# A change to a kernel

A Trainium2 kernel in raw Bass. Each change is traced through the code before it is run; then its result is given, and at the end why.

## The inputs

From the reference program:

~~~python
D_MODEL = 1024
BATCH = 1
SEQ = 256
DEPTH = 2
ROPE_THETA = 10000.0
NORM_EPS = 1e-6
QBLK = 128
NEG = -1e30
A_HEADS = 6
A_HEAD_DIM = 64
A_CONFIGS = ((128, 1), (512, 4), (2048, 16))
B_HEADS = 6
B_NOPE = 64
B_ROPE = 32
B_V = 64
B_Q_LORA = 384
B_KV_LORA = 128
C_HEADS = 4
C_QK = 32
C_V = 2 * C_QK
C_SUBLN_EPS = 1e-5
A_WIDTH = A_HEADS * A_HEAD_DIM
B_WIDTH = B_HEADS * B_V
C_WIDTH = C_HEADS * C_V
MIX_WIDTH = A_WIDTH + B_WIDTH + C_WIDTH
IN_SPLITS = (A_WIDTH, A_WIDTH, A_WIDTH,
             B_Q_LORA, B_KV_LORA, B_ROPE,
             C_HEADS * 2 * C_QK, C_HEADS * 2 * C_QK, C_WIDTH)
IN_COLS = int(sum(IN_SPLITS))
D_FF = 4 * D_MODEL
DEPTH_2 = 4
N_MIXERS = 3
N_RET = len(range(0, DEPTH_2, N_MIXERS))
N_CF = len(range(1, DEPTH_2, N_MIXERS))
N_SC = len(range(2, DEPTH_2, N_MIXERS))
RET_HEADS = 4
RET_DK = D_MODEL // RET_HEADS
RET_VDIM = 2 * D_MODEL
RET_DV = RET_VDIM // RET_HEADS
RET_CHUNK = 128
RET_IN = 2 * D_MODEL + 2 * RET_VDIM
ROPE_BASE = 10000.0
def setup_inputs(seed=0):
    out = dict(first_inputs(seed))
    for name, value in second_inputs(seed + 1).items():
        if name != "x":
            out[name + "_2"] = value
    return out
def setup_inputs(seed=0):
    import zlib
    import numpy as np
    out = dict(_drawn_inputs(seed))
    spreads = {}
    factors = {'mla_q_norm_g': 7.759,
     'mla_kv_norm_g': 3.167,
     'cf_b_pw1_2': 6.71,
     'cf_b_dw_2': 3.241,
     'cf_ln_b_2': 7.594,
     'cf_b_pw2_2': 4.181}
    for name, (base, spread) in spreads.items():
        noise = np.random.default_rng([zlib.crc32(name.encode()), seed]).standard_normal(out[name].shape)
        drawn = base * np.exp(spread * noise) if base else spread * noise
        out[name] = jnp.asarray(drawn.astype(out[name].dtype))
    for name, factor in factors.items():
        out[name] = (out[name] * factor).astype(out[name].dtype)
    return out
~~~

## The kernel

This version passes the check below. Parts that the changes do not touch are left out, as marked.

~~~python
from contextlib import ExitStack
import math
import concourse.bass as bass
from concourse import mybir
F32 = mybir.dt.float32
F32R = mybir.dt.float32r
I32 = mybir.dt.int32
ALU = mybir.AluOpType
ACT = mybir.ActivationFunctionType
AX = mybir.AxisListType
P = 128
D = 1024
S = 256
NT = S // P
KC = D // P
FF = 4 * D
# ... lines 17 to 29 left out
GROUPS = (2, 3, 0, 1, 4)
UQ, UKV, LAST_A, LAST_B = 8, 10, 9, 11
RH, RDK, RDV = 4, 256, 512
CFK, SCK = 31, 3
# ... lines 34 to 40 stand in the diff
ROWS = {}
_n = 0
for _name, _count in (("ln1", 2), ("ln2", 2), ("norm", 16), ("gn", 4), ("bpw1", 2), ("wdw", CFK), ("bdw", 1),
                      ("lng", 1), ("lnb", 1), ("wconv", SCK), ("qn", 2), ("kvn", 2)):
    ROWS[_name] = _n
    _n += _count
N_ROWS = _n
ROWS_AT = [N_ROWS if c == 0 else ROWS["kvn"] if c < BQ // P else ROWS["qn"] for c in range(KC)]
TWO_PI_PARTS = (6.28125, 0.00193500518798828125, 3.0199159795e-07)
PI_BELOW = 3.1415925
SECTIONS = ([("attn", 0), ("mlp1", 0), ("attn", 1), ("mlpf", 1)]
            + [(k, i) for i, m in enumerate(("ret", "cf", "sc", "ret")) for k in (m, "mlp2")])
TILES = {"attn": 16, "mlp1": 32, "mlpf": 32, "mlp2": 32, "ret": 32, "cf": 12, "sc": 16}
# ... lines 54 to 62 left out
ALL = "attn mlp1 mlpf mlp2 ret cf sc"
# ... lines 64 to 67 left out
        self.kind, self.layer = SECTIONS[index]
        self.index = index
# ... lines 70 to 75 left out
class Stage:
    def __init__(self, sem, incs):
        self.sem = sem
        self.base = [sum(incs.get(k, 0) for k, _ in SECTIONS[:i]) for i in range(len(SECTIONS) + 1)]
    def at(self, sec, n):
        v = n + self.base[sec.index]
        return max(v, 0) if isinstance(v, int) else v
class Chain:
    def __init__(self, eng, sem):
        self.eng, self.sem, self.n = eng, sem, 0
    def mark(self, ins):
        ins.then_inc(self.sem, 1)
        self.n += 1
        return self.n
    def link(self, ins):
        self.eng.wait_ge(self.sem, self.mark(ins))
N_TILES = sum(TILES[k] for k, _ in SECTIONS)
def build(nc, a, out):
    ctx = ExitStack()
    with ctx:
        def sb(name, shape, dt=F32):
            return ctx.enter_context(nc.sbuf_tensor(name, shape, dt))
        def sem(name):
            return ctx.enter_context(nc.semaphore(name))
        w_raw = sb("w_raw", [P, RING, TW])
        w_hi = sb("w_hi", [P, RING, TW], F32R)
        w_lo = sb("w_lo", [P, RING, TW], F32R)
        x = sb("x_res", [P, NT, D])
        xT = sb("xT", [P, KC, 2, S], F32R)
        xT_h, xT_l = xT[:, :, 0, :], xT[:, :, 1, :]
        u_h = sb("u_h", [P, 2, 2, S], F32R)
        u_l = sb("u_l", [P, 2, 2, S], F32R)
        arena = sb("arena", [P, 16384])
        ident = sb("ident", [P, P])
        rope = sb("rope", [P, NT, 96])
        masks = sb("masks", [P, 2, 384])
        gcol = sb("gcol", [P, KC, N_ROWS])
        row = sb("row", [P, D])
        cs = sb("cs", [P, NT, 2, 128])
        lam_rows = sb("lam_rows", [P, DEPTH1, 4 * CQ])
# ... lines 116 to 121 stand in the diff
            v = arena[:, start:start + n]
            if len(shape) == 2:
                return v.rearrange("p (a b) -> p a b", a=shape[0])
            if len(shape) == 3:
                return v.rearrange("p (a b c) -> p a b c", a=shape[0], b=shape[1])
            return v
# ... lines 128 to 137 left out
        mixed = region(8000, NT, D)
        qkT = region(10048, 2, 512)
        sm = region(11072, 2, 384)
        pT = region(11840, 2, 384)
        rope_a, rope_b = region(12608, 768), region(13376, 768)
# ... lines 143 to 150 stand in the diff
        rg = region(12288, NT, 2048)
        rST = region(0, RH, 384)
        rD = region(1536, RH, 384)
        ry = region(8192, NT, 2048)
# ... lines 155 to 172 stand in the diff
        sy = region(5760, 2, 2, S)
        ss, ms, rstd, r2 = st[:, 0:2], st[:, 2:4], st[:, 4:6], st[:, 6:8]
        pss, pms, prs = st[:, 76:80], st[:, 10:12], st[:, 12:14]
# ... lines 176 to 181 left out
        mv = sb("mv", [P, RH * NT, 2])
        gvar, grs, gshift = sb("gvar", [P, 8]), sb("grs", [P, 8]), sb("gshift", [P, 8])
        bns = sb("bns", [P, 4, 6])
        mhalf = sb("mhalf", [P, 8])
# ... lines 186 to 194 left out
        rstd_ready = Stage(sem("rstd_ready"), times(2, "attn ret cf sc"))
# ... lines 196 to 201 left out
        wu_sb = Stage(sem("wu_sb"), times(2, "cf sc"))
        uT_ready = Stage(sem("uT_ready"), times(2, MLP + " cf sc"))
        evac_a = Stage(sem("evac_a"), {"attn": 5, "ret": 12})
        evac_v = Stage(sem("evac_v"), {"attn": 5, "ret": 8})
        feed_T = Stage(sem("feed_T"), {"attn": 4, "ret": 8, "cf": 4})
        feed_hi = Stage(sem("feed_hi"), {**times(16, MLP), "attn": 4, "ret": 8, "cf": 4, "sc": 4})
        feed_lo = Stage(sem("feed_lo"), {**times(16, MLP), "attn": 4, "ret": 8, "cf": 4, "sc": 4})
# ... lines 209 to 224 left out
        rope_done = Stage(sem("rope_done"), {"attn": 1, "ret": 4})
# ... lines 226 to 238 left out
        qk_T = Stage(sem("qk_T"), {"ret": 8})
        qk_a = Stage(sem("qk_a"), {"ret": 4})
        qk_v = Stage(sem("qk_v"), {"ret": 4})
        decay_in = Stage(sem("decay_in"), {"ret": 16})
# ... lines 243 to 260 stand in the diff
        gates_sb = Stage(sem("gates_sb"), {"sc": 8})
        z_done = Stage(sem("z_done"), {"sc": 4})
        y_ready = Stage(sem("y_ready"), {"sc": 4})
# ... lines 264 to 269 left out
        vec_step, pool_step, act_step = sem("vec_step"), sem("pool_step"), sem("act_step")
        stored = sem("stored")
        sections = [Section(i) for i in range(len(SECTIONS))]
        pairs = [(sections[i - 1] if i else None, sec) for i, sec in enumerate(sections)]
        def gain(name, index, c):
            r = ROWS[name] + index
            return gcol[:, c, r:r + 1]
        def xT_bank(c, t):
# ... lines 278 to 283 stand in the diff
            if m < AH:
                return (pr[:, :, QA + m * AD:QA + (m + 1) * AD], pr[:, :, KA + m * AD:KA + (m + 1) * AD],
                        pr[:, :, VA + m * AD:VA + (m + 1) * AD], AD, AD ** -0.5, 0)
# ... lines 287 to 300 left out
        def row_load(name, src, n=D):
            r = ROWS[name]
            return rows[r:r + src.shape[0], 0:n], src, rows_in
        gn = a["ret_gn_g_2"].rearrange("l (h n) -> (l h) n", n=D)
# ... lines 305 to 310 left out
        def tiles_of(sec):
# ... lines 312 to 347 left out
            elif sec.kind == "sc":
                w = a["sc_w_in_2"][0].rearrange("(c p) n -> p c n", p=P)
                outs = list(down_tiles(a["sc_w_out_2"][0], D))
                for n in range(16):
                    if n in SC_OUT:
                        yield outs[SC_OUT.index(n)]
                    else:
                        j = max(i for i in range(4) if SC_UP[i] <= n)
                        c = (n - SC_UP[j]) * D + j * 256
# ... lines 357 to 362 left out
        def _(sp):
            def load(sec, c, view):
                slot = sec.slot(c)
                sp.wait_ge(lo_ready[slot], sec.fill(c))
                n = view.shape[1] * view.shape[2]
                dst = w_raw[:, slot, 0:n].rearrange("p (c n) -> p c n", c=view.shape[1])
                sp.dma_start(dst, view).then_inc(raw_in[slot], 16)
            for dst, src, s in (*row_loads[6:],
                                (lam_rows[:].rearrange("p l n -> p (l n)"), a["diff_lambda"].rearrange("(o l) a b -> o (l a b)", o=1).to_broadcast([P, DEPTH1 * 4 * CQ]), lam_in),
# ... lines 372 to 380 stand in the diff
                sp.dma_start(out[0, t * P:(t + 1) * P, :], x[:, t, :]).then_inc(stored, 16)
            sp.wait_ge(stored, 16 * NT)
        @block.tensor
        def _(pe):
# ... lines 385 to 388 left out
            def three(dst, lh, ll, rh, rl, start, stop):
                pe.matmul(dst, lh, rh, start=start, stop=False)
                pe.matmul(dst, lh, rl, start=False, stop=False)
                return pe.matmul(dst, ll, rh, start=False, stop=stop)
            def feed_x(prev, sec, t):
                src = xn if sec.kind in ("cf", "sc") else x
                if t == 1:
                    pe.wait_ge(xT_lo.sem, xT_lo.at(sec, KC))
                for h in range(2):
                    if sec.kind in ("cf", "sc"):
                        pe.wait_ge(xn_ready.sem, xn_ready.at(sec, t + 1))
                    elif prev is not None:
# ... lines 401 to 440 left out
            def turn_ups(sec, t, src, ready):
                ready()
                for j in range(2):
                    for c in range(2):
                        at = (2 * j + c) * P
                        ins = pe.transpose(ps[:, 4 + j, c * S + t * P:c * S + (t + 1) * P], src[:, t, at:at + P], ident[:])
                    if t == 1:
                        ins.then_inc(uT_ready.sem, 1)
# ... lines 449 to 457 left out
            def up(sec, bank, c, between=None):
                slot = tile_ready(sec, c)
                for f in range(2):
                    if f == 1 and between:
                        between()
                    for kc in range(KC):
                        wsl = slice(kc * 256 + f * P, kc * 256 + (f + 1) * P)
                        ins = three(ps[:, bank, f * S:(f + 1) * S], w_hi[:, slot, wsl], w_lo[:, slot, wsl],
                                    xT_h[:, kc, :], xT_l[:, kc, :], kc == 0, kc == KC - 1)
                ins.then_inc(used[slot], 1)
# ... lines 468 to 526 left out
            def mlp(prev, sec, then):
                first_ups(prev, sec)
                turn_ups(sec, 0, usq, lambda: pe.wait_ge(sq_done.sem, sq_done.at(sec, 1)))
                up_halves(sec, 2, 2, lambda: turn_ups(sec, 1, usq, lambda: pe.wait_ge(sq_done.sem, sq_done.at(sec, 2))))
# ... lines 531 to 631 left out
            def ret(prev, sec, then):
# ... lines 633 to 662 left out
                for h in range(RH):
                    for kt in range(2):
                        for c in range(2):
                            cq, ck = 2 * h + c, 8 + 2 * h + c
                            dst = ps[:, 4 + h, 0:S] if kt == 0 else ps[:, 4 + h, S:S + P]
                            ins = pe.matmul(dst, rqkT[:, ck, kt * P:(kt + 1) * P], rqkT[:, cq, kt * P:S], start=c == 0, stop=c == 1)
# ... lines 669 to 671 left out
                pe.wait_ge(ret_decayed.sem, ret_decayed.at(sec, RH))
# ... lines 673 to 678 left out
                def ready(k):
                    if k == 0:
                        pe.wait_ge(y_normed.sem, y_normed.at(sec, RH))
                    if k == 1:
                        pe.wait_ge(evac_a.sem, evac_a.at(sec, 12))
                    pe.wait_ge(y_gated.sem, y_gated.at(sec, k // 2 + 1))
                out_steps(sec, 8, 24, ry, ready, then)
# ... lines 686 to 708 stand in the diff
                def ups(j, q0=0):
                    for q in range(q0, 3):
                        m = 3 * j + q
# ... lines 712 to 717 left out
                        up(sec, 4 + m % 4, SC_UP[j] + q, (lambda: turn_ups(sec, 1, swide, lambda: pe.wait_ge(wu_sb.sem, wu_sb.at(sec, 2))))
                           if m == 2 else None)
                first_ups(prev, sec)
                turn_ups(sec, 0, swide, lambda: pe.wait_ge(wu_sb.sem, wu_sb.at(sec, 1)))
# ... lines 722 to 744 left out
        def _(act):
            def prepare(sec, c):
                if sec.tile0 + c + AHEAD >= N_TILES:
                    return
                slot, fill = sec.slot(c + AHEAD), sec.fill(c + AHEAD)
                act.wait_ge(raw_in[slot], fill * 16 + 16)
                act.wait_ge(used[slot], fill)
                act.activation(w_hi[:, slot, :], w_raw[:, slot, :], ACT.Copy).then_inc(hi_ready[slot], 1)
            def load_row(sec):
# ... lines 754 to 756 left out
                act.dma_start(row[:], src.to_broadcast([P, D])).then_inc(row_in.sem, 16)
            def sum_added(prev, t):
                if prev.kind in POST.split():
                    for h in range(2):
# ... lines 761 to 771 left out
                        scale = r2[:, t:t + 1] if prev.kind == "mlp2" else 1.0
                        act.activation(two(junk)[:, h, :], src, ACT.Square, scale=scale, accum_out=pss[:, b:b + 1]).then_inc(post_sq.sem, 1)
# ... lines 774 to 781 left out
            def feed_x(sec, t):
                name, idx = norm_of(sec)
                for c in range(KC):
                    if c % 2 == 0:
                        act.wait_ge(xT_ready.sem, xT_ready.at(sec, 4 * t + c // 2 + 1))
                    act.activation(xT_h[:, c, t * P:(t + 1) * P], xT_bank(c, t), ACT.Copy,
                                   scale=gain(name, idx, c)).then_inc(xT_hi.sem, 1)
            def begin(prev, sec):
# ... lines 790 to 807 left out
                if sec.kind not in ("attn", "mlp1"):
                    if prev is not None:
                        act.wait_ge(x_half.sem, x_half.at(prev, 4))
# ... lines 811 to 816 stand in the diff
                    else:
                        act.wait_ge(used[sec.slot(1)], sec.fill(1) + 1)
                    act.activation(relu[:, t, :], ps[:, t, :], ACT.Relu).then_inc(relu_done.sem, 1)
                prepare(sec, 1)
                prepare(sec, 2)
                for k in range(2):
                    act.wait_ge(uT_ready.sem, uT_ready.at(sec, k + 1))
                    act.activation(u_h[:, k, :, :].rearrange("p a b -> p (a b)"), ps[:, 4 + k, :], ACT.Copy).then_inc(feed_hi.sem, 1)
                for k in range(2, STEPS):
                    act.wait_ge(used[sec.slot(2 * k - 2)], sec.fill(2 * k - 2) + 1)
                    act.wait_ge(sum_done.sem, sum_done.at(sec, k - 3))
                    act.activation(two(ulow[:, k % 2, :]), ps[:, up_bank(k):up_bank(k) + 2, S:2 * S], ACT.Copy).then_inc(low_sb.sem, 1)
# ... lines 829 to 831 left out
                    act.activation(u_h[:, k % 2, :, :].rearrange("p a b -> p (a b)"), sq[:, k % 2, :], ACT.Copy).then_inc(feed_hi.sem, 1)
                    prepare(sec, 2 * k)
            def evac(sec, g, n=512):
# ... lines 835 to 840 left out
                elif g < 8:
                    dst = rqk[:, 0, 512 * g:512 * g + 512] if g < 4 else rv[:, 0, 512 * (g - 4):512 * (g - 3)]
# ... lines 843 to 847 left out
            def angles():
                act.wait_ge(angle_ready, 1)
                act.activation(cs[:, :, 1, :], s_r, ACT.Sin)
                act.activation(s_n, s_r, ACT.Sin, scale=0.5).then_inc(sin_ready, 1)
# ... lines 852 to 854 left out
            def attn(prev, sec):
# ... lines 856 to 862 left out
                for p in range(4):
# ... lines 864 to 866 left out
                    if p == 2:
                        for c in range(4):
                            act.wait_ge(lat_T.sem, lat_T.at(sec, c // 2 + 1))
                            act.activation(u_h[:, c // 2, c % 2, :], ps[:, 4 + c // 2, (c % 2) * S:(c % 2 + 1) * S], ACT.Copy,
                                           scale=gain("qn" if c < 3 else "kvn", sec.layer, c % 3)).then_inc(lat_hi.sem, 1)
# ... lines 872 to 893 left out
                for s in range(MAPS + 1):
                    if s < MAPS:
# ... lines 896 to 899 left out
                        act.activation(qkT[0:d, m % 2, :], ps[0:d, 4 + m % 2, :], ACT.Copy).then_inc(qkT_sb.sem, 1)
# ... lines 901 to 909 left out
                for k in range(4):
# ... lines 911 to 913 left out
                    act.activation(u_h[:, k % 2, :, :].rearrange("p a b -> p (a b)"), ps[:, 4 + k % 2, :], ACT.Copy).then_inc(feed_hi.sem, 1)
                    if k >= 2:
                        prepare(sec, 11 + k)
            def ret(prev, sec):
                def norm(h):
                    act.wait_ge(gn_shift.sem, gn_shift.at(sec, h + 1))
                    for t in range(NT):
                        j = 2 * h + t
                        ins = act.activation(ry[:, t, h * RDV:(h + 1) * RDV], ps[:, 4 + 2 * (h % 2) + t, :], ACT.Identity,
                                             scale=grs[:, j:j + 1], bias=gshift[:, j:j + 1])
# ... lines 924 to 933 left out
                for b in range(0, 8, 2):
                    act.wait_ge(qk_T.sem, qk_T.at(sec, b + 1))
                    act.activation(rqkT[:, 2 * b:2 * b + 2, :].rearrange("p a b -> p (a b)"), ps[:, 4 + b % 4, :],
                                   ACT.Copy).then_inc(qk_a.sem, 1)
# ... lines 938 to 955 left out
                for k in range(8):
# ... lines 957 to 959 left out
                    for c in range(2):
                        g = 2 * (sec.layer // 3) + (2 * k + c) // 8
                        ins = act.activation(u_h[:, k % 2, c, :], ps[:, 4 + k % 2, c * S:(c + 1) * S], ACT.Copy,
                                             scale=gain("gn", g, (2 * k + c) % 8))
                    ins.then_inc(feed_hi.sem, 1)
# ... lines 965 to 970 stand in the diff
                        act.wait_ge(wu_ready.sem, wu_ready.at(sec, 1))
                    else:
                        act.wait_ge(used[sec.slot(1)], sec.fill(1) + 1)
                    act.activation(cwide[:, t, :], ps[:, t, :], ACT.Copy).then_inc(wu_sb.sem, 1)
                for j in range(4):
# ... lines 976 to 982 left out
                    act.wait_ge(glu_done.sem, glu_done.at(sec, j - 1))
                    for f in range(2):
                        c = 2 * j + f
# ... lines 986 to 1003 stand in the diff
                    act.wait_ge(feed_T.sem, feed_T.at(sec, k + 1))
                    act.wait_ge(feed_lo.sem, feed_lo.at(sec, k - 1))
                    for f in range(2):
                        c = 2 * k + f
                        ins = act.activation(csl[:, k % 2, f, :], ps[:, 4 + k % 2, f * S:(f + 1) * S], ACT.Silu,
                                             scale=gain("lng", 0, c), bias=gain("lnb", 0, c))
# ... lines 1010 to 1013 left out
                    act.activation(u_h[:, k % 2, :, :], csl[:, k % 2, :, :], ACT.Copy).then_inc(feed_hi.sem, 1)
                    if k >= 2:
                        prepare(sec, 7 + k)
            def sc(prev, sec):
                def high(k):
# ... lines 1019 to 1021 left out
                    act.activation(u_h[:, k % 2, :, :], sy[:, k % 2, :, :], ACT.Copy).then_inc(feed_hi.sem, 1)
                begin(prev, sec)
                for t in range(NT):
# ... lines 1025 to 1028 left out
                    act.activation(swide[:, t, :], ps[:, t, :], ACT.Copy).then_inc(wu_sb.sem, 1)
                for n in range(15):
# ... lines 1031 to 1036 left out
                    if q < 2:
# ... lines 1038 to 1043 left out
                        dst = (sgb, sgc)[q]
                        act.activation(dst[:, j % 2, :, :].rearrange("p a b -> p (a b)"), ps[:, 4 + (3 * j + q) % 4, :],
                                       ACT.Copy).then_inc(gates_sb.sem, 1)
# ... lines 1047 to 1051 left out
            for dst, src, s in ((ident[:], a["c_ident"], ident_in), *row_loads[:6],
# ... lines 1053 to 1055 left out
                with nc.allow_non_contiguous_dma(reason="256 positions"):
                    act.dma_start(dst, src).then_inc(s, 16)
# ... lines 1058 to 1063 left out
        def rotate(eng, step, v, h, half, cos, sin, ra, rb):
            shape = [P, h, 2, half]
# ... lines 1066 to 1069 left out
            step.link(eng.tensor_tensor(rb4, v4, sin.unsqueeze(1).unsqueeze(1).to_broadcast(shape), ALU.mult))
            eng.tensor_tensor(v4[:, :, 0, :], ra4[:, :, 0, :], rb4[:, :, 1, :], ALU.subtract)
            return eng.tensor_tensor(v4[:, :, 1, :], rb4[:, :, 0, :], ra4[:, :, 1, :], ALU.add)
        @block.gpsimd
        def _(pool):
            step = Chain(pool, pool_step)
            def rsqrt(dst, mid, src, n, scale, eps):
                step.link(pool.tensor_scalar(mid, src, scale, eps, ALU.mult, ALU.add))
                return pool.tensor_tensor(dst, mid, mhalf[:, 0:n], ALU.pow)
            def begin(prev, sec):
                for t in range(NT):
# ... lines 1081 to 1083 left out
                    if prev is not None and prev.kind == "mlpf":
                        pool.wait_ge(fin_ss.sem, fin_ss.at(prev, t + 1))
                        rsqrt(frs[:, t:t + 1], fms[:, t:t + 1], fss[:, t:t + 1], 1, 1.0 / D, EPS).then_inc(fin_rs.sem, 1)
                    if sec is not None and sec.kind in ("cf", "sc"):
                        pool.wait_ge(ss_ready.sem, ss_ready.at(sec, t + 1))
                        rsqrt(rstd[:, t:t + 1], ms[:, t:t + 1], ss[:, t:t + 1], 1, 1.0 / D, EPS).then_inc(rstd_ready.sem, 1)
                if sec is not None and sec.kind in ("attn", "ret"):
                    for t in range(NT):
# ... lines 1092 to 1098 stand in the diff
                step.link(pool.tensor_scalar(lms[:, 2:4], lss[:, 2:4], 1.0 / BKV, EPS, ALU.mult, ALU.add))
                pool.tensor_tensor(lrs, lms, mhalf[:, 0:4], ALU.pow).then_inc(lat_rs.sem, 1)
                pool.wait_ge(q_done.sem, q_done.at(sec, 1))
                pool.wait_ge(rope_done.sem, rope_done.at(sec, 1))
                for t in range(NT):
                    ins = rotate(pool, step, qb[:, t, :, BN:BQD], BH, BR // 2, rope[:, t, 64:80], rope[:, t, 80:96],
                                 rope_a[:, 0:BH * BR], rope_b[:, 0:BH * BR])
                    if t == 0:
                        step.link(ins)
# ... lines 1108 to 1112 left out
                for t in range(NT):
                    ins = rotate(pool, step, pr[:, t, QC0:VC0].rearrange("p (h d) -> p h d", d=CQ), 4 * CH, CQ // 2,
                                 rope[:, t, 64:80], rope[:, t, 80:96], rope_a[:, 0:512], rope_b[:, 0:512])
                    if t == 0:
                        step.link(ins)
# ... lines 1118 to 1120 left out
                rsqrt(srs, sms, sss, 8, 1.0 / CV, SUB_EPS).then_inc(sub_rs.sem, 1)
            def ret(sec):
                for h in range(RH):
                    pool.wait_ge(gn_var.sem, gn_var.at(sec, h + 1))
# ... lines 1125 to 1132 stand in the diff
                dict(attn=attn, mlp1=mlp, mlpf=mlp, mlp2=mlp, ret=ret, cf=cf, sc=mlp)[sec.kind](sec)
            begin(sections[-1], None)
        @block.vector
        def _(vec):
            step = Chain(vec, vec_step)
            tt, ts, stt = vec.tensor_tensor, vec.tensor_scalar, vec.scalar_tensor_tensor
            def prepare(sec, c):
                if sec.tile0 + c + AHEAD < N_TILES:
                    slot = sec.slot(c + AHEAD)
                    vec.wait_ge(hi_ready[slot], sec.fill(c + AHEAD) + 1)
                    tt(w_lo[:, slot, :], w_raw[:, slot, :], w_hi[:, slot, :].bitcast(F32), ALU.subtract).then_inc(lo_ready[slot], 1)
            def post_scale(prev, t):
                vec.wait_ge(post_sq.sem, post_sq.at(prev, 2 * t + 2))
                step.link(ts(pms[:, t:t + 1], pss[:, 2 * t:2 * t + 1], pss[:, 2 * t + 1:2 * t + 2], 1.0 / D, ALU.add, ALU.mult))
                ts(pms[:, t:t + 1], pms[:, t:t + 1], EPS, None, ALU.add).then_inc(post_sum.sem, 1)
            def add(prev, t):
# ... lines 1149 to 1151 left out
                if prev.kind in ("mlp2", "ret", "sc"):
                    vec.wait_ge(post_sq.sem, post_sq.at(prev, 2 * t + 1))
                for h in range(2):
# ... lines 1155 to 1161 left out
                    if prev.kind == "attn":
                        tt(x[:, t, c], ps[:, b, :], x[:, t, c], ALU.add).then_inc(x_half.sem, 1)
                    elif prev.kind == "mlp1":
                        stt(x[:, t, c], ps[:, b, :], r2[:, t:t + 1], x[:, t, c], ALU.mult, ALU.add).then_inc(x_half.sem, 1)
                    elif prev.kind == "mlpf":
                        stt(x[:, t, c], ps[:, b, :], r2[:, t:t + 1], x[:, t, c], ALU.mult, ALU.add).then_inc(xf_half.sem, 1)
                    elif prev.kind == "cf":
                        tt(chh[:, t, c], ps[:, b, :], cbias[:, c], ALU.add).then_inc(hh_ready.sem, 1)
# ... lines 1170 to 1176 left out
                if prev.kind in POST.split():
# ... lines 1178 to 1181 left out
                    for h in range(2):
                        c = slice(h * 512, (h + 1) * 512)
                        stt(x[:, t, c], part[:, c], prs[:, t:t + 1], x[:, t, c], ALU.mult, ALU.add).then_inc(x_half.sem, 1)
                if prev.kind == "mlpf":
                    vec.wait_ge(xf_half.sem, xf_half.at(prev, 2 * t + 2))
                    vec.wait_ge(fin_rs.sem, fin_rs.at(prev, t + 1))
                    for h in range(2):
                        c = slice(h * 512, (h + 1) * 512)
                        stt(x[:, t, c], x[:, t, c], frs[:, t:t + 1], row[:, c], ALU.mult, ALU.mult).then_inc(x_half.sem, 1)
# ... lines 1191 to 1197 left out
            def begin(prev, sec):
                for t in range(NT):
# ... lines 1200 to 1203 left out
                    if sec.kind in ("cf", "sc"):
                        vec.wait_ge(x_half.sem, x_half.at(prev, 2 * t + 2))
                        vec.wait_ge(rstd_ready.sem, rstd_ready.at(sec, t + 1))
                        ts(xn[:, t, :], x[:, t, :], rstd[:, t:t + 1], None, ALU.mult).then_inc(xn_ready.sem, 1)
# ... lines 1208 to 1210 left out
            def mlp(prev, sec):
# ... lines 1212 to 1217 left out
                for t in range(NT):
                    vec.wait_ge(relu_done.sem, relu_done.at(sec, t + 1))
                    stt(usq[:, t, :], ps[:, t, :], 0.0, relu[:, t, :], ALU.max, ALU.mult).then_inc(sq_done.sem, 1)
# ... lines 1221 to 1229 left out
                for k in range(2, STEPS):
                    vec.wait_ge(low_sb.sem, low_sb.at(sec, k - 1))
                    tt(two(uadd[:, k % 2, :]), ps[:, up_bank(k):up_bank(k) + 2, 0:S], two(ulow[:, k % 2, :]), ALU.add).then_inc(sum_done.sem, 1)
                    vec.wait_ge(sum_done.sem, sum_done.at(sec, k - 1))
                    vec.wait_ge(feed_lo.sem, feed_lo.at(sec, k - 1))
                    stt(sq[:, k % 2, :], uadd[:, k % 2, :], 0.0, uadd[:, k % 2, :], ALU.max, ALU.mult).then_inc(sq_done.sem, 1)
# ... lines 1236 to 1239 left out
            def finish_setup():
                vec.wait_ge(sin_ready, 1)
                step.link(stt(cs[:, :, 0, :], s_n, -2.0, s_n, ALU.mult, ALU.mult))
                ts(cs[:, :, 0, :], cs[:, :, 0, :], 1.0, None, ALU.add).then_inc(cos_ready, 1)
# ... lines 1244 to 1251 left out
            def attn(prev, sec):
                c64, s64 = [rope[:, t, 0:32] for t in range(NT)], [rope[:, t, 32:64] for t in range(NT)]
                c32, s32 = [rope[:, t, 64:80] for t in range(NT)], [rope[:, t, 80:96] for t in range(NT)]
                def evac(p, n=512):
# ... lines 1256 to 1258 left out
                    ts(pr[:, 1, c:c + n], ps[:, 2 * (p % 2) + 1, 0:n], rstd[:, 1:2], None, ALU.mult).then_inc(evac_v.sem, 1)
# ... lines 1260 to 1314 left out
                for s in range(1, MAPS + 3):
                    m = s - 1
                    if m < MAPS:
                        scale = head(m)[4]
# ... lines 1319 to 1328 left out
                    if m >= 0:
                        vec.wait_ge(pv_ready.sem, pv_ready.at(sec, m + 1))
                        dst = mixed_head(m)
# ... lines 1332 to 1335 left out
                        if not second:
                            tt(dst, src, rzb, ALU.mult).then_inc(head_done.sem, 1)
                        else:
                            t2 = tmp[:, 0:128].rearrange("p (t d) -> p t d", t=NT)
                            step.link(tt(t2, src, rzb, ALU.mult))
                            stt(dst, t2, neglam[:, sec.layer:sec.layer + 1], dst, ALU.mult, ALU.add).then_inc(head_done.sem, 1)
# ... lines 1342 to 1349 left out
                    if s == C_END + 2:
# ... lines 1351 to 1354 left out
                        vec.tensor_reduce(sss, tmp[:, 0:512].rearrange("p (h d) -> p h d", d=CV), AX.X, ALU.add).then_inc(sub_ss.sem, 1)
# ... lines 1356 to 1368 left out
            def ret(prev, sec):
                def evac(g):
                    vec.wait_ge(used[sec.slot(2 * g + 1)], sec.fill(2 * g + 1) + 1)
                    dst = rqk[:, 1, 512 * g:512 * g + 512] if g < 4 else rv[:, 1, 512 * (g - 4):512 * (g - 3)]
                    ts(dst, ps[:, 2 * (g % 2) + 1, :], rstd[:, 1:2], None, ALU.mult).then_inc(evac_v.sem, 1)
                def statistics(h):
# ... lines 1375 to 1380 left out
                    ins.then_inc(gn_var.sem, 1)
                def shift(h):
                    vec.wait_ge(gn_rs.sem, gn_rs.at(sec, h + 1))
                    j = 2 * h
                    stt(gshift[:, j:j + 2], mv[:, j:j + 2, 0], -1.0, grs[:, j:j + 2], ALU.mult, ALU.mult).then_inc(gn_shift.sem, 1)
                def gate(h):
# ... lines 1387 to 1389 left out
                    tt(v, v, rg[:, :, h * RDV:(h + 1) * RDV], ALU.mult).then_inc(y_gated.sem, 1)
# ... lines 1391 to 1418 left out
                for h in range(RH):
                    vec.wait_ge(ret_scores.sem, ret_scores.at(sec, h + 1))
                    tt(rST[:, h, :], ps[:, 4 + h, 0:384], rD[:, h, :], ALU.mult).then_inc(ret_decayed.sem, 1)
# ... lines 1422 to 1438 left out
                for k in range(8):
# ... lines 1440 to 1442 left out
                    for c in range(2):
                        g = 2 * (sec.layer // 3) + (2 * k + c) // 8
                        ins = stt(u_l[:, k % 2, c, :], ps[:, 4 + k % 2, c * S:(c + 1) * S], gain("gn", g, (2 * k + c) % 8),
                                  u_h[:, k % 2, c, :].bitcast(F32), ALU.mult, ALU.subtract)
                    ins.then_inc(feed_lo.sem, 1)
                    if k >= 2:
                        prepare(sec, 23 + k)
# ... lines 1450 to 1478 stand in the diff
                        vec.wait_ge(uT_ready.sem, uT_ready.at(sec, 2))
                    else:
# ... lines 1481 to 1516 stand in the diff
                    if k >= 2:
                        prepare(sec, 7 + k)
                vec.wait_ge(bias_in.sem, bias_in.at(sec, 16))
            def sc(prev, sec):
                def low(k):
                    vec.wait_ge(feed_hi.sem, feed_hi.at(sec, k + 1))
                    tt(u_l[:, k % 2, :, :], sy[:, k % 2, :, :], u_h[:, k % 2, :, :].bitcast(F32), ALU.subtract).then_inc(feed_lo.sem, 1)
# ... lines 1524 to 1528 left out
                for j in range(4):
# ... lines 1530 to 1536 left out
                    tt(sz[:, j % 2, :, SCK - 1:], ps[:, 4 + (3 * j + 2) % 4, :].rearrange("p (c n) -> p c n", c=2),
# ... lines 1538 to 1549 left out
                    tt(sy[:, j % 2, :, :], scv[:, :, :], sgb[:, j % 2, :, :], ALU.mult).then_inc(y_ready.sem, 1)
# ... lines 1551 to 1576 left out
            ts(s_r, s_r, -PI_BELOW, PI_BELOW, ALU.max, ALU.min).then_inc(angle_ready, 1)
# ... lines 1578 to 1596 left out
def constants():
# ... lines 1598 to 1612 left out
    lg = np.log1p(-np.exp2(-5.0 - np.arange(RH)))
# ... lines 1614 to 1617 left out
            "c_masks": np.ascontiguousarray(masks, dtype=f), "c_invfreq": inv.astype(f)[None],
            "c_decay": np.ascontiguousarray(decay, dtype=f)}
def kernel(**inputs):
# ... lines 1621 to 1627 stand in the diff
        arrays[name + "_dram"] = v
        aps[name] = nc.dram_tensor(name + "_dram", v.shape, mybir.dt.from_np(v.dtype), kind="ExternalInput").ap()
    out = nc.dram_tensor("out_dram", (1, S, D), F32, kind="ExternalOutput").ap()
# ... lines 1631 to 1633 left out
~~~

## The check

Each version is built for the chip and then run in the instruction-level simulator with its race detector on. The run must end, and the outputs must be finite and agree with the reference within bounds. A version can fail by a data race, a semaphore race, a deadlock, NaN or inf, wrong values, a read of memory that it has not written, or a refusal by the build. The simulator fills memory that was never written with NaN and refuses most reads of bytes that still belong to an earlier tile. The race detector takes semaphore waits and drains, with what follows from them, as order. Queue order serves between TensorE's matmuls and transposes, except in the row-tile case below; on another engine it does not order a compute instruction's write after an earlier compute instruction's read, whatever the distance. It also counts as data races, when nothing orders them, two engines on one PSUM bank and 32-partition quadrant, reads included; two matmuls from different row tiles of one tiling mode into one bank and quadrant; and two Pool instructions in which different Q7 cores both read or both write the same 16 partitions, the cores being counted from each operand's start partition. A wait on an engine's compute instruction covers its earlier compute instructions. Most reads of SBUF or PSUM bytes last written under another tensor's name are refused, padding included.

## Change 1, to the kernel above

~~~diff
--- before.py
+++ after.py
@@ -34,7 +34,7 @@
 EPS, SUB_EPS, LN_EPS = 1e-6, 1e-5, 1e-5
 BQD = BN + BR
 RING = 4
-CONV_VEC, CONV_PE = (0, 1, 2, 3, 4, 5), (6, 7)
+Z_RING, Z_LEN, TAP_SETS = 3, 284, 8
 AHEAD = 3
 TW = 2048
 STEPS = FF // 256
@@ -116,6 +116,7 @@
         sub_g = sb("sub_g", [P, DEPTH1, CV])
         st = sb("st", [P, 96])
         pos_i = sb("pos_i", [P, NT], I32)
+        z4 = sb("z4", [P, Z_RING, 4, Z_LEN])
         ps = ctx.enter_context(nc.psum_tensor("ps", [P, 8, 512], F32))
         def region(start, *shape):
             n = math.prod(shape)
@@ -143,8 +144,8 @@
         relu = region(1024, 2, 512)
         sq = region(2048, 2, 512)
         usq = region(3072, 2, 512)
-        uadd = region(4096, 2, 512)
-        ulow = region(5120, 2, 512)
+        uadd = relu
+        ulow = usq
         rqk = region(0, NT, 2048)
         rv = region(4096, NT, 2048)
         rqkT = region(8192, 16, S)
@@ -155,18 +156,18 @@
         rope_ra = [region(8192 + 2048 * i, 8, 128) for i in range(2)]
         rope_rb = [region(8192 + 2048 * i + 1024, 8, 128) for i in range(2)]
         xn = region(0, NT, D)
-        cz = region(2048, KC, CFK - 1 + S)
-        csg = region(4352, 2, 2, S)
-        ccv = region(5376, KC, S)
-        ch = region(7424, NT, D)
-        csl = region(9472, 2, 2, S)
-        cbias = region(10496, D)
-        chh = region(11520, NT, D)
-        codd = region(1024, S)
-        cwide, swide = region(6400, 2, 512), region(7168, 2, 512)
-        def cdiag(d):
-            at = 7424 + P * d if d < 54 else P * (d - 54)
-            return arena[:, at:at + P]
+        ccv = region(0, KC, S)
+        cz = region(2048, KC, CFK - 1 + S + 2)
+        tap_rows = region(4352, 4, KC, TAP_SETS)
+        tap_w = arena[:, 4608:4608 + 4 * KC * TAP_SETS * 32].rearrange("p (g c r m) -> p g c r m", g=4, c=KC, r=TAP_SETS)
+        tap_col = region(12800, 4, KC * TAP_SETS)
+        tap_mask, tap_half = region(13056, 32), region(13088, 32)
+        csg = region(12800, 2, 2, S)
+        cwide, swide = region(15360, 2, 512), region(7168, 2, 512)
+        ch = region(4608, NT, D)
+        csl = region(6656, 2, 2, S)
+        cbias = region(7680, D)
+        chh = region(8704, NT, D)
         sgb, sgc = region(2048, 2, 2, S), region(3072, 2, 2, S)
         sz = region(4096, 2, 2 * (S + SCK - 1)).rearrange("p a (c n) -> p a c n", c=2)
         scv = region(5248, 2, S)
@@ -243,18 +244,18 @@
         ret_scores = Stage(sem("ret_scores"), {"ret": RH})
         ret_decayed = Stage(sem("ret_decayed"), {"ret": RH})
         ret_pv = Stage(sem("ret_pv"), {"ret": RH})
-        gn_var = Stage(sem("gn_var"), {"ret": RH, "cf": 1})
-        gn_rs = Stage(sem("gn_rs"), {"ret": RH, "cf": 1})
-        gn_shift = Stage(sem("gn_shift"), {"ret": RH, "cf": 1})
+        gn_var = Stage(sem("gn_var"), {"ret": RH, "cf": 2})
+        gn_rs = Stage(sem("gn_rs"), {"ret": RH, "cf": 2})
+        gn_shift = Stage(sem("gn_shift"), {"ret": RH, "cf": 2})
         y_normed = Stage(sem("y_normed"), {"ret": RH, "cf": 2})
         y_gated = Stage(sem("y_gated"), {"ret": RH})
         sig_ready = Stage(sem("sig_ready"), {"cf": 4})
         glu_done = Stage(sem("glu_done"), {"cf": 4})
-        conv_v = Stage(sem("conv_v"), {"cf": 1})
-        conv_e = Stage(sem("conv_e"), {"cf": len(CONV_PE)})
-        conv_a = Stage(sem("conv_a"), {"cf": len(CONV_PE)})
-        diag_ready = Stage(sem("diag_ready"), {"cf": len(CONV_PE)})
-        conv_T = Stage(sem("conv_T"), {"cf": 1})
+        taps_sorted, taps_in, taps_ready = sem("taps_sorted"), sem("taps_in"), sem("taps_ready")
+        z_in = Stage(sem("z_in"), {"cf": 256 * KC})
+        conv_e = Stage(sem("conv_e"), {"cf": KC})
+        conv_a = Stage(sem("conv_a"), {"cf": KC})
+        conv_T = Stage(sem("conv_T"), {"cf": 3})
         silu_done = Stage(sem("silu_done"), {"cf": 4})
         bias_in = Stage(sem("bias_in"), {"cf": 16})
         hh_ready = Stage(sem("hh_ready"), {"cf": 4})
@@ -278,6 +279,8 @@
             return ps[:, 4 + c // 2, c % 2 * S + t * P:c % 2 * S + (t + 1) * P]
         def up_bank(k):
             return 6 - 2 * (k % 2)
+        def before_cf(sec):
+            return sec.index + 1 < len(sections) and sections[sec.index + 1].kind == "cf"
         def two(v):
             return v.rearrange("p (a b) -> p a b", a=2)
         def head(m):
@@ -372,9 +375,20 @@
                                 (sub_g[:].rearrange("p l n -> p (l n)"), a["diff_subln_g"].rearrange("(o l) n -> o (l n)", o=1).to_broadcast([P, DEPTH1 * CV]), lam_in)):
                 sp.dma_start(dst, src).then_inc(s, 16)
             sp.dma_start(x[:], a["x"][0].rearrange("(t p) n -> p t n", p=P)).then_inc(x_in, 16)
+            def shifted(sec, c):
+                sp.wait_ge(glu_done.sem, glu_done.at(sec, c // 2 + 1))
+                if c >= Z_RING:
+                    sp.wait_ge(conv_e.sem, conv_e.at(sec, c - Z_RING + 1))
+                for t in range(4):
+                    for g in range(4):
+                        sp.dma_start(z4[32 * t:32 * t + 32, c % Z_RING, g, :],
+                                     cz[32 * g:32 * g + 32, c, t:t + Z_LEN]).then_inc(z_in.sem, 16)
             for sec in sections:
                 for c, view in enumerate(tiles_of(sec)):
                     load(sec, c, view)
+                    if sec.kind == "cf" and c in (5, 7, 9, 11):
+                        shifted(sec, c - 5)
+                        shifted(sec, c - 4)
             last = sections[-1]
             for t in range(NT):
                 sp.wait_ge(x_half.sem, x_half.at(last, 2 * t + 2))
@@ -686,23 +700,46 @@
             def cf(prev, sec, then):
                 first_ups(prev, sec)
                 turn_ups(sec, 0, cwide, lambda: pe.wait_ge(wu_sb.sem, wu_sb.at(sec, 1)))
-                for n in range(2, 8):
-                    if n >= 4:
-                        pe.wait_ge(glu_done.sem, glu_done.at(sec, n // 2 - 1))
-                    up(sec, 4 + n % 4, n, (lambda: turn_ups(sec, 1, cwide, lambda: pe.wait_ge(wu_sb.sem, wu_sb.at(sec, 2))))
-                       if n == 2 else None)
+                def conv(c):
+                    if c == 0:
+                        pe.wait_ge(taps_ready, 1)
+                    if c >= 4:
+                        pe.wait_ge(conv_a.sem, conv_a.at(sec, c - 3))
+                    pe.wait_ge(z_in.sem, z_in.at(sec, 256 * (c + 1)))
+                    for r in range(TAP_SETS):
+                        for g in range(4):
+                            ins = pe.matmul(ps[32 * g:32 * g + 32, c % 4, 0:S], tap_w[:, g, c, r, :],
+                                            z4[:, c % Z_RING, g, 4 * r:4 * r + S], start=r == 0, stop=r == TAP_SETS - 1)
+                    ins.then_inc(conv_e.sem, 1)
+                def back(c, t):
+                    return pe.transpose(ps[:, 4 + 2 * t + c // 4, (c % 4) * P:(c % 4 + 1) * P], ccv[:, c, t * P:(t + 1) * P], ident[:])
+                up(sec, 6, 2, lambda: turn_ups(sec, 1, cwide, lambda: pe.wait_ge(wu_sb.sem, wu_sb.at(sec, 2))))
+                conv(0)
+                conv(1)
+                up(sec, 7, 3)
+                pe.wait_ge(glu_done.sem, glu_done.at(sec, 1))
+                up(sec, 4, 4)
+                conv(2)
+                conv(3)
+                up(sec, 5, 5)
+                pe.wait_ge(glu_done.sem, glu_done.at(sec, 2))
+                up(sec, 6, 6)
+                up(sec, 7, 7)
+                conv(4)
+                conv(5)
                 pe.wait_ge(glu_done.sem, glu_done.at(sec, 4))
-                for n, c in enumerate(CONV_PE):
-                    pe.wait_ge(diag_ready.sem, diag_ready.at(sec, n + 1))
-                    for k in range(CFK):
-                        ins = pe.matmul(ps[:, n, 0:S], cdiag(CFK * n + k), cz[:, c, k:k + S], start=k == 0, stop=k == CFK - 1)
-                    ins.then_inc(conv_e.sem, 1)
-                pe.wait_ge(conv_v.sem, conv_v.at(sec, 1))
-                pe.wait_ge(conv_a.sem, conv_a.at(sec, len(CONV_PE)))
-                for c in range(KC):
-                    for t in range(NT):
-                        ins = pe.transpose(ps[:, 4 + 2 * t + c // 4, (c % 4) * P:(c % 4 + 1) * P], ccv[:, c, t * P:(t + 1) * P], ident[:])
+                pe.wait_ge(conv_a.sem, conv_a.at(sec, 4))
+                for t in range(NT):
+                    for c in range(4):
+                        ins = back(c, t)
                 ins.then_inc(conv_T.sem, 1)
+                conv(6)
+                conv(7)
+                pe.wait_ge(conv_a.sem, conv_a.at(sec, KC))
+                for t in range(NT):
+                    for c in range(4, KC):
+                        ins = back(c, t)
+                    ins.then_inc(conv_T.sem, 1)
                 pe.wait_ge(y_normed.sem, y_normed.at(sec, 2))
                 out_steps(sec, 4, 8, ch, lambda k: None, then)
             def sc(prev, sec, then):
@@ -811,6 +848,12 @@
                     load_row(sec)
             def mlp(prev, sec):
                 begin(prev, sec)
+                if before_cf(sec):
+                    act.wait_ge(taps_sorted, 1)
+                    for t in range(4):
+                        for g in range(4):
+                            act.dma_start(tap_col[32 * t:32 * t + 32, g, :],
+                                          tap_rows[32 * g:32 * g + 32, t, :, :].rearrange("p c r -> p (c r)")).then_inc(taps_in, 16)
                 for t in range(NT):
                     if t == 0:
                         act.wait_ge(wu_ready.sem, wu_ready.at(sec, 1))
@@ -965,6 +1008,9 @@
                     if k >= 2:
                         prepare(sec, 23 + k)
             def cf(prev, sec):
+                def conv_out(c):
+                    act.wait_ge(conv_e.sem, conv_e.at(sec, c + 1))
+                    act.activation(ccv[:, c, :], ps[:, c % 4, 0:S], ACT.Identity, bias=gain("bdw", 0, c)).then_inc(conv_a.sem, 1)
                 begin(prev, sec)
                 for t in range(NT):
                     if t == 0:
@@ -986,18 +1032,15 @@
                         ins = act.activation(csg[:, j % 2, f, :], ps[:, 4 + (2 * j + 1) % 4, f * S:(f + 1) * S], ACT.Sigmoid,
                                              bias=gain("bpw1", 1, c))
                     ins.then_inc(sig_ready.sem, 1)
-                    n_diag = len(CONV_PE) * CFK
-                    for d in range(j * n_diag // 4, (j + 1) * n_diag // 4):
-                        ins = act.activation(cdiag(d), ident[:], ACT.Copy, scale=gain("wdw", d % CFK, CONV_PE[d // CFK]))
-                        if d % CFK == CFK - 1:
-                            ins.then_inc(diag_ready.sem, 1)
+                    if j in (1, 2):
+                        conv_out(2 * j - 2)
+                        conv_out(2 * j - 1)
                 prepare(sec, 8)
-                for n, c in enumerate(CONV_PE):
-                    act.wait_ge(conv_e.sem, conv_e.at(sec, n + 1))
-                    act.activation(ccv[:, c, :], ps[:, n, 0:S], ACT.Identity, bias=gain("bdw", 0, c)).then_inc(conv_a.sem, 1)
+                for c in range(4, KC):
+                    conv_out(c)
                 act.dma_start(cbias, a["cf_b_pw2_2"].to_broadcast([P, D])).then_inc(bias_in.sem, 16)
-                act.wait_ge(gn_shift.sem, gn_shift.at(sec, 1))
-                for t in range(NT):
+                for t in range(NT):
+                    act.wait_ge(gn_shift.sem, gn_shift.at(sec, t + 1))
                     act.activation(two(ch[:, t, :]), ps[:, 4 + 2 * t:6 + 2 * t, :], ACT.Identity, scale=grs[:, t:t + 1],
                                    bias=gshift[:, t:t + 1]).then_inc(y_normed.sem, 1)
                 for k in range(4):
@@ -1092,7 +1135,20 @@
                         pool.wait_ge(ss_ready.sem, ss_ready.at(sec, t + 1))
                         rsqrt(rstd[:, t:t + 1], ms[:, t:t + 1], ss[:, t:t + 1], 1, 1.0 / D, EPS).then_inc(rstd_ready.sem, 1)
             def mlp(sec):
-                pass
+                if not before_cf(sec):
+                    return
+                w = ROWS["wdw"]
+                step.link(pool.tensor_copy(tap_rows, gcol[:, :, w:w + 32].rearrange("p c (r t) -> p t c r", t=4)))
+                pool.memset(tap_rows[:, 3, :, TAP_SETS - 1], 0.0).then_inc(taps_sorted, 1)
+                pool.tensor_tensor(tap_mask, ident[:, 0:32], ident[:, 32:64], ALU.add)
+                step.link(pool.tensor_tensor(tap_half, ident[:, 64:96], ident[:, 96:128], ALU.add))
+                step.link(pool.tensor_tensor(tap_mask, tap_mask, tap_half, ALU.add))
+                pool.wait_ge(taps_in, 256)
+                shape = [P, KC * TAP_SETS, 32]
+                for g in range(4):
+                    ins = pool.tensor_tensor(tap_w[:, g, :, :, :].rearrange("p c r m -> p (c r) m"), tap_mask.unsqueeze(1).to_broadcast(shape),
+                                             tap_col[:, g, :].unsqueeze(2).to_broadcast(shape), ALU.mult)
+                ins.then_inc(taps_ready, 1)
             def attn(sec):
                 pool.wait_ge(lat_ss.sem, lat_ss.at(sec, 1))
                 step.link(pool.tensor_scalar(lms[:, 0:2], lss[:, 0:2], 1.0 / BQ, EPS, ALU.mult, ALU.add))
@@ -1125,8 +1181,9 @@
                     j = 2 * h
                     rsqrt(grs[:, j:j + 2], gvar[:, j:j + 2], mv[:, j:j + 2, 1], 2, 1.0, LN_EPS).then_inc(gn_rs.sem, 1)
             def cf(sec):
-                pool.wait_ge(gn_var.sem, gn_var.at(sec, 1))
-                rsqrt(grs[:, 0:2], gvar[:, 0:2], mv[:, 0:2, 1], 2, 1.0, LN_EPS).then_inc(gn_rs.sem, 1)
+                for t in range(NT):
+                    pool.wait_ge(gn_var.sem, gn_var.at(sec, t + 1))
+                    rsqrt(grs[:, t:t + 1], gvar[:, t:t + 1], mv[:, t:t + 1, 1], 1, 1.0, LN_EPS).then_inc(gn_rs.sem, 1)
             step.link(pool.memset(mhalf[:], -0.5))
             for prev, sec in pairs:
                 begin(prev, sec)
@@ -1450,29 +1507,9 @@
             def cf(prev, sec):
                 vec.wait_ge(feed_lo.sem, feed_lo.at(prev, STEPS))
                 vec.memset(cz[:, :, 0:CFK - 1], 0.0)
+                vec.memset(cz[:, :, CFK - 1 + S:], 0.0)
                 begin(prev, sec)
                 prepare(sec, 0)
-                def convolve(c):
-                    marks = [0, 0]
-                    for k in range(CFK):
-                        dst = (ccv[:, c, :], codd)[k % 2]
-                        if k == 0:
-                            ins = ts(dst, cz[:, c, 0:S], gain("wdw", 0, c), gain("bdw", 0, c), ALU.mult, ALU.add)
-                        elif k == 1:
-                            if odd_free[0]:
-                                vec.wait_ge(vec_step, odd_free[0])
-                            ins = ts(dst, cz[:, c, 1:1 + S], gain("wdw", 1, c), None, ALU.mult)
-                        else:
-                            vec.wait_ge(vec_step, marks[k % 2])
-                            ins = stt(dst, cz[:, c, k:k + S], gain("wdw", k, c), dst, ALU.mult, ALU.add)
-                        marks[k % 2] = step.mark(ins)
-                    vec.wait_ge(vec_step, max(marks))
-                    ins = tt(ccv[:, c, :], ccv[:, c, :], codd, ALU.add)
-                    if c == CONV_VEC[-1]:
-                        ins.then_inc(conv_v.sem, 1)
-                    else:
-                        odd_free[0] = step.mark(ins)
-                odd_free = [0]
                 def glu(j):
                     vec.wait_ge(sig_ready.sem, sig_ready.at(sec, j + 1))
                     if j == 0:
@@ -1481,36 +1518,28 @@
                         vec.wait_ge(used[sec.slot(2 * j)], sec.fill(2 * j) + 1)
                     for f in range(2):
                         c = 2 * j + f
-                        ins = stt(cz[:, c, CFK - 1:], ps[:, 4 + 2 * j % 4, f * S:(f + 1) * S], gain("bpw1", 0, c),
+                        ins = stt(cz[:, c, CFK - 1:CFK - 1 + S], ps[:, 4 + 2 * j % 4, f * S:(f + 1) * S], gain("bpw1", 0, c),
                                   csg[:, j % 2, f, :], ALU.add, ALU.mult)
                     ins.then_inc(glu_done.sem, 1)
-                    vec.wait_ge(glu_done.sem, glu_done.at(sec, j + 1))
                 prepare(sec, 1)
                 glu(0)
-                prepare(sec, 2)
-                convolve(0)
-                prepare(sec, 3)
-                glu(1)
-                prepare(sec, 4)
-                convolve(1)
-                prepare(sec, 5)
-                glu(2)
-                prepare(sec, 6)
+                for n in range(2, 7):
+                    prepare(sec, n)
+                    if n in (3, 5):
+                        glu(n // 2)
                 prepare(sec, 7)
                 glu(3)
                 prepare(sec, 8)
-                for c in CONV_VEC[2:]:
-                    convolve(c)
                 vec.wait_ge(conv_T.sem, conv_T.at(sec, 1))
                 for t in range(NT):
-                    for h in range(2):
-                        ins = vec.bn_stats(bns[:, 2 * t + h, :], ps[:, 4 + 2 * t + h, :])
-                step.link(ins)
-                for t in range(NT):
-                    ins = vec.bn_aggr(mv[:, t, :], bns[:, 2 * t:2 * t + 2, :].rearrange("p a b -> p (a b)"))
-                ins.then_inc(gn_var.sem, 1)
-                vec.wait_ge(gn_rs.sem, gn_rs.at(sec, 1))
-                stt(gshift[:, 0:2], mv[:, 0:2, 0], -1.0, grs[:, 0:2], ALU.mult, ALU.mult).then_inc(gn_shift.sem, 1)
+                    vec.bn_stats(bns[:, 2 * t, :], ps[:, 4 + 2 * t, :])
+                for t in range(NT):
+                    vec.wait_ge(conv_T.sem, conv_T.at(sec, t + 2))
+                    step.link(vec.bn_stats(bns[:, 2 * t + 1, :], ps[:, 5 + 2 * t, :]))
+                    vec.bn_aggr(mv[:, t, :], bns[:, 2 * t:2 * t + 2, :].rearrange("p a b -> p (a b)")).then_inc(gn_var.sem, 1)
+                for t in range(NT):
+                    vec.wait_ge(gn_rs.sem, gn_rs.at(sec, t + 1))
+                    stt(gshift[:, t:t + 1], mv[:, t:t + 1, 0], -1.0, grs[:, t:t + 1], ALU.mult, ALU.mult).then_inc(gn_shift.sem, 1)
                 for k in range(4):
                     vec.wait_ge(feed_hi.sem, feed_hi.at(sec, k + 1))
                     tt(u_l[:, k % 2, :, :], csl[:, k % 2, :, :], u_h[:, k % 2, :, :].bitcast(F32), ALU.subtract).then_inc(feed_lo.sem, 1)
@@ -1621,7 +1650,7 @@
     import numpy as np
     import concourse.bacc as bacc
     from concourse.bass_utils import run_bass_kernel_spmd
-    nc = bacc.Bacc("TRN2", target_bir_lowering=False, num_devices=1)
+    nc = bacc.Bacc("TRN2", target_bir_lowering=False, num_devices=1, dynamic_dma_scratch_size=2048)
     arrays, aps = {}, {}
     for name, v in [(n, inputs[n]) for n in NAMES] + list(constants().items()):
         v = np.ascontiguousarray(v)
~~~

### Trace

1. The hunks in order.
   - `CONV_VEC, CONV_PE` become `Z_RING, Z_LEN, TAP_SETS = 3, 284, 8`.
   - `z4` [P,3,4,284] F32 is added, 13632 bytes per partition.
   - `uadd = relu` and `ulow = usq` vacate arena 4096–6144.
   - The cf regions move: `ccv` 0–2048, `cz` 2048–4352, `tap_rows` 4352–4608, `tap_w` 4608–12800, `tap_col` 12800–13056, `tap_mask`/`tap_half` to 13120, `csg` 12800–13824, `cwide` 15360–16384, `ch`, `csl`, `cbias`, `chh` 4608–10752.
   - `gn_*` count 2 per cf. New semaphores are `taps_*` and `z_in` (2048); `conv_e`/`conv_a` count 8 and `conv_T` counts 3.
   - `before_cf` is added; SP gains `shifted`, 16 DMAs per chunk.
   - PE cf: `conv` in banks 0–3, `back` in banks 4–7.
   - ACT mlp issues 16 `tap_col` DMAs; ACT cf gets `conv_out` and a per-t norm.
   - Pool builds taps before cf and does a per-t rsqrt.
   - Vector drops `convolve`, clears the `cz` tail and splits the statistics.
   - The DMA scratch is set to 2048.

2. Does sharing `relu` with `uadd`, and `usq` with `ulow`, overwrite live data? ACT writes `ulow` at k=2 after `used` of tile 2. PE put `turn_ups(sec, 1, usq, ...)` inside that tile, so its `usq` reads are complete. That turn waited `sq_done` 2, so the Vector reads of `relu` precede `low_sb`, which Vector awaits before writing `uadd`. Closed by `act.wait_ge(used[sec.slot(2 * k - 2)], ...)`.

3. Tap building. `gcol[:, :, w:w + 32]` takes 31 tap rows plus the `bdw` row, index 31 = (r=7, t=3). The linked copy precedes `pool.memset(tap_rows[:, 3, :, TAP_SETS - 1], 0.0)`, so that entry becomes 0. ACT waits `taps_sorted` 1; the DMA for (t,g) puts channel 32g+i, tap 4r+t on partition 32t+i. Pool waits all 256 of `taps_in`, the complete total of 16 DMAs, so no partial count is used. `tap_mask` sums four identity blocks, with links before each dependent use. The region's earlier users belong to ret; Pool's begin lines for that boundary are left out and are not judged.

4. Do the sigmoids into `csg` overwrite `tap_col` while Pool reads it? Pool's later `rsqrt(...).then_inc(rstd_ready.sem, 1)` follows the tap products, and its link wait covers them. Vector awaits `rstd_ready` before `xn`, PE awaits `xn_ready`, and ACT's sigmoids follow the resulting matmuls. Ordered.

5. Convolution values. `z4[32t+i, g, n] = cz[32g+i, c, n+t]`. The last read is 28+255 = 283, inside 284; the last copied column of `cz` is 3+283 = 286, which the new tail memset over 286–287 writes. At r=7, t=3 the weight is 0. The output for channel 32g+m lands on partition 32g+m. Each fp32 matmul has K=128, 32 output columns at 0/32/64/96 and N=256, all legal. `start` at r=0 clears only its own quadrant of the bank, as the Trainium skill's PSUM page measures, so the four interleaved groups do not disturb one another.

6. Do the waits close a cycle? SP issues tiles 0–5, then chunks 0 and 1 on `glu_done` 1. glu(0) needs `uT_ready` 2, raised inside up(2), and tile 4, already issued. conv(0) and conv(1) then run. Chunk 3 waits `conv_e` 1; chunks 4 and 5 wait `conv_e` 2 and 3 and glu(2), which needs up(4), up(5) and tile 8, issued by then. Chunks 6 and 7 wait `conv_e` 4 and 5 and glu(3). Tile 10, needed before glu(3), loads after chunk 5, which does not need glu(3). No cycle.

7. PSUM reuse: conv(4) waits `conv_a` 1 for bank 0, conv(7) needs `conv_a` 4 for bank 3. `wu_sb` 2 frees banks 0 and 1 before conv(0). First-half transposes use banks 4 and 6 after `glu_done` 4; second-half ones use 5 and 7 while Vector reads 4 and 6, each gated by `conv_T` t+2. No bank clash.

8. Now the count on `z_in`. SP runs `sp.dma_start(z4[...], cz[...]).then_inc(z_in.sem, 16)` 16 times for chunk 0, then immediately 16 times for chunk 1. `shifted(sec, 1)` waits `glu_done` 1, already met; `conv_e` is waited only for c ≥ 3. So 32 DMAs are in flight on one semaphore. PE's conv(0) waits `z_in` 256. Can 256 be reached without all of chunk 0? Fifteen chunk-0 DMAs give 240 and one chunk-1 DMA gives 16: yes.

9. Does issue from one SP queue exclude that? The Trainium skill's DMA page states that completion is not FIFO per issuing engine, and warns that two DMAs in flight sharing one semaphore let a wait pass before the earlier one has landed. Nothing makes chunk 1 wait for chunk 0, and the final total is not what is awaited. The pattern recurs: chunk 2's wait for 768 while chunk 3 may be in flight, since chunk 3 needs only `conv_e` 1. By contrast, `raw_in[slot]` is kept per slot, and `taps_in` and `stored` are awaited at their full totals.

10. Slot reuse itself is sound: chunk 3 overwrites slot 0 only after `conv_e` 1. Of the remaining reuse, `ch`, `csl` and `cbias` over `tap_w` follow `conv_e` 8 through ACT's `conv_out` calls. `ccv` over `xn` follows PE's transposes through `conv_e`.

11. Weighing: the values, bank order and queue progress hold up on the printed lines, and an SBUF total cannot be formed from them. The fault met first is structural: `z_in` 256 can be satisfied by increments of chunk 1 in place of chunk 0, whatever the actual timing. A stale `z4` read would be its consequence. The forecast is a semaphore race at the first convolution wait.

Verdict before the run: it fails with a semaphore race (chance of passing: 14 in 100).

### Result

The version failed with a semaphore race.

~~~text
SemaphoreRace: PE (I-6944) waits for semaphore $182 z_in >= 256, which can be met by SP (I-394) (incremented it to 16), SP (I-395) (incremented it to 32), SP (I-396) (incremented it to 48), SP (I-397) (incremented it to 64), SP (I-398) (incremented it to 80), SP (I-399) (incremented it to 96), SP (I-400) (incremented it to 112), SP (I-401) (incremented it to 128), SP (I-402) (incremented it to 144), SP (I-403) (incremented it to 160), SP (I-404) (incremented it to 176), SP (I-405) (incremented it to 192), SP (I-406) (incremented it to 208), SP (I-407) (incremented it to 224), SP (I-408) (incremented it to 240), SP (I-409) (incremented it to 256) and also by SP (I-397) (incremented it to 64), SP (I-398) (incremented it to 80), SP (I-399) (incremented it to 96), SP (I-400) (incremented it to 112), SP (I-401) (incremented it to 128), SP (I-402) (incremented it to 144), SP (I-403) (increment
~~~

## Trying a fix

Steps 8 and 9 found it: PE I-6944 is `conv(0)` awaiting 256 of $182, and SP I-394 to I-409 are chunk 0. The alternative list, cut short, omits I-394 to I-396. A repair needs one semaphore per `z4` slot, with a matching count.

~~~diff
--- before.py
+++ after.py
@@ -253,5 +253,5 @@
         glu_done = Stage(sem("glu_done"), {"cf": 4})
         taps_sorted, taps_in, taps_ready = sem("taps_sorted"), sem("taps_in"), sem("taps_ready")
-        z_in = Stage(sem("z_in"), {"cf": 256 * KC})
+        z_in = [Stage(sem(f"z_in{i}"), {"cf": 256 * len(range(i, KC, Z_RING))}) for i in range(Z_RING)]
         conv_e = Stage(sem("conv_e"), {"cf": KC})
         conv_a = Stage(sem("conv_a"), {"cf": KC})
@@ -383,5 +383,5 @@
                     for g in range(4):
                         sp.dma_start(z4[32 * t:32 * t + 32, c % Z_RING, g, :],
-                                     cz[32 * g:32 * g + 32, c, t:t + Z_LEN]).then_inc(z_in.sem, 16)
+                                     cz[32 * g:32 * g + 32, c, t:t + Z_LEN]).then_inc(z_in[c % Z_RING].sem, 16)
             for sec in sections:
                 for c, view in enumerate(tiles_of(sec)):
@@ -706,5 +706,6 @@
                     if c >= 4:
                         pe.wait_ge(conv_a.sem, conv_a.at(sec, c - 3))
-                    pe.wait_ge(z_in.sem, z_in.at(sec, 256 * (c + 1)))
+                    z_slot = z_in[c % Z_RING]
+                    pe.wait_ge(z_slot.sem, z_slot.at(sec, 256 * (c // Z_RING + 1)))
                     for r in range(TAP_SETS):
                         for g in range(4):
~~~

Chunk c+3 shares chunk c's semaphore, but SP issues it only after `conv_e` c+1, which follows PE's wait for chunk c. Each wait therefore counts exactly its own 16 DMAs: totals 768, 768 and 512. Two more semaphores are needed, within the 256 if few follow $182. The queue order is unchanged, so no cycle appears. A remaining risk is a hidden race where the tap regions meet left-out arena users; a pass is still the likelier outcome. Chance of passing: 77 in 100.

The patched version passed the check.

The pass confirms one semaphore per `z4` slot; the patched version was not run on a chip. The patch cures the fault, lets chunks stay in flight together and costs only two more semaphores. "A repair needs one semaphore per `z4` slot" is too strict: if SP waited for each chunk's full count before it issued the next chunk, the shared `z_in` would also be safe, but no two chunks would then be in flight together. "Each wait therefore counts exactly its own 16 DMAs" is false from chunk 3 on: its wait for 512 covers chunk 0's 16 as well. The feared race with left-out arena users did not show.

## Why change 1 failed

Completions are not FIFO per issuing engine, as the Trainium skill's DMA page states, so groups in flight together need a semaphore each where a wait asks for less than their joint total. An increment that a wait did not count is safe when ordered after that wait, which `conv_e` gives chunk c+3. Before the change `cz` was read directly, with no DMA between, and `glu_done` ordered the reads. On a chip the same early count could let PE read stale `z4` (not run).

The trace in hindsight. The forecast before the run was right, and steps 8 and 9 decided it. Step 3 set aside the arena's earlier users as left out. The patched version keeps the other hunks, so its pass clears, for the simulator and for the change as a whole, the doubts on `uadd = relu`, `csg` over `tap_col`, bank reuse, the SP wait order and the unformed SBUF total. It settles nothing about the chip.

To carry over. When several groups of DMAs raise one semaphore, check whether a later group can be in flight while an intermediate count is awaited; the order in which the engine issues them does not make that count mean the first group has landed.
